# A change to a kernel

A Trainium2 kernel in raw Bass. Each change is traced through the code before it is run; then its result is given, and at the end why.

## The inputs

From the reference program:

~~~python
D_MODEL = 1024
BATCH = 1
SEQ = 512
DEPTH = 1
HEAD_DIM = 64
ATTN_GROUPS = ((128, 1), (512, 4), (2048, 16))
ATTN_HEADS_PER_GROUP = 4
ATTN_HEADS = ATTN_HEADS_PER_GROUP * len(ATTN_GROUPS)
ATTN_WIDTH = ATTN_HEADS * HEAD_DIM
ATTN_OUT_WIDTH = ATTN_HEADS_PER_GROUP * HEAD_DIM
ATTN_BLOCK = 128
ROPE_THETA = 500000.0
ROPE_DIM = HEAD_DIM // 4
RWKV_HEADS = D_MODEL // HEAD_DIM
RWKV_WIDTH = RWKV_HEADS * HEAD_DIM
DECAY_LORA = 64
ICLR_LORA = 64
GATE_LORA = 128
D_FF = 4 * D_MODEL
NORM_EPS = 1e-6
GN_EPS = 64e-5
NEG_INF = -1e30
SPLITS = (ATTN_WIDTH, ATTN_WIDTH, ATTN_WIDTH,
          RWKV_WIDTH, RWKV_WIDTH, RWKV_WIDTH,
          DECAY_LORA, ICLR_LORA, GATE_LORA,
          D_MODEL, D_MODEL)
ATTN_QKV_WIDTH = 3 * ATTN_WIDTH
SHIFT_WIDTH = 3 * RWKV_WIDTH + DECAY_LORA + ICLR_LORA + GATE_LORA
IN_WIDTH = sum(SPLITS)
DEPTH_2 = 2
PLE_DIM = 256
Q_BLOCK = 128
EPS = 1e-6
MLA_HEADS = 8
MLA_Q_RANK = 256
MLA_KV_RANK = 128
MLA_NOPE = 64
MLA_ROPE = 32
def setup_inputs(seed=0):
    out = dict(first_inputs(seed))
    for name, value in second_inputs(seed + 1).items():
        if name != "x":
            out[name + "_2"] = value
    return out
def setup_inputs(seed=0):
    import zlib
    import numpy as np
    out = dict(_drawn_inputs(seed))
    spreads = {}
    factors = {'norm_ffn_pre': 3.283,
     'iclr_a0': 5.085,
     'gn_w': 3.936,
     'gn_b': 5.45,
     'g_q_lora_2': 8.0,
     'g_kv_lora_2': 6.906,
     'g_mla_q_2': 8.0,
     'g_mla_k_2': 8.0,
     'g_diff_q_2': 4.142,
     'g_diff_k_2': 4.327,
     'lam_q1_2': 3.19,
     'lam_q2_2': 8.0,
     'lam_k2_2': 4.911,
     'g_win_q_2': 8.0,
     'g_win_k_2': 8.0,
     'conv_b_2': 4.649,
     'g_ple_in_2': 5.987}
    for name, (base, spread) in spreads.items():
        noise = np.random.default_rng([zlib.crc32(name.encode()), seed]).standard_normal(out[name].shape)
        drawn = base * np.exp(spread * noise) if base else spread * noise
        out[name] = jnp.asarray(drawn.astype(out[name].dtype))
    for name, factor in factors.items():
        out[name] = (out[name] * factor).astype(out[name].dtype)
    return out
~~~

## The kernel

This version passes the check below. Parts that the changes do not touch are left out, as marked.

~~~python
from contextlib import ExitStack
import numpy as np
import concourse.bass as bass
from concourse import mybir
F32 = mybir.dt.float32
F32R = mybir.dt.float32r
I32 = mybir.dt.int32
ALU = mybir.AluOpType
ACT = mybir.ActivationFunctionType
AX = mybir.AxisListType.X
P = 128
T = 512
NQ = T // P
D = 1024
KD = D // P
TILES = 8
RAW = 2
SPLIT = 2
BANKS = 4
ARENA = 45
AH, HD = 12, 64
# ... lines 22 to 29 left out
MH, NOPE, ROPE, MV = 8, 64, 32, 64
MQ = NOPE + ROPE
QR, KVR = 256, 128
DH, DV = 4, 128
WH, WKV = 8, 2
# ... lines 35 to 38 left out
ADA_N = 2 * D
# ... lines 40 to 45 left out
G_WIN = (1, 6, 1, 0)
LAG_MLA, LAG_DIFF, LAG_WIN = 2, 4, 2
SLOPES = [2.0 ** (-8.0 * (n + 1) / (DH + WH)) for n in range(DH + WH)]
# ... lines 49 to 54 left out
def tile_of(name, layer, row, col, rows=P, cols=P, at_row=0, at_col=0):
    return (name, layer, row, rows, col, cols, at_row, at_col)
def weight_plan():
    plan = []
    def mat(tag, name, layer, col, k=KD, row=0):
        for t in range(k):
            plan.append((tag, [tile_of(name, layer, row + t * P, col)]))
# ... lines 62 to 111 left out
    for l in range(LAYERS):
# ... lines 113 to 117 left out
        c0 = QR + KVR + ROPE
        gates = c0 + 3 * 512 + 512 + 256
# ... lines 120 to 145 left out
        for t in range(KD):
            for n in range(4):
                plan.append(("dv", [tile_of("w_in_2", l, t * P, c0 + 1024 + n * P)]))
        gate(1, G_DIFF[0], KD - G_DIFF[0])
        branch(1)
        for n in range(4):
            mat("sqk", "w_in_2", l, c0 + 1536 + n * P)
        for kv in range(WKV):
# ... lines 154 to 161 stand in the diff
        for n in range(4, KD):
            mat("out2", "w_out_2", l, n * P)
        for n in range(KD):
            mat("ple", "w_ple_proj_2", l, n * P, k=2)
        def up2(g):
            for n in hidden_group(g):
                mat("gate_up", "w_ffn_gate_2", l, n * P)
# ... lines 169 to 187 left out
    at, n = {}, 0
# ... lines 189 to 191 left out
        at[name] = n
# ... lines 193 to 212 left out
    row, col = i[:, None], i[None, :]
# ... lines 214 to 251 left out
    for at, d in ((M_MOD4, 4), (M_MOD16, 16)):
# ... lines 253 to 256 left out
class Signals:
    def __init__(self, nc, ctx):
        self.nc, self.ctx, self.of = nc, ctx, {}
    def __getitem__(self, name):
        if name not in self.of:
            self.of[name] = self.ctx.enter_context(self.nc.semaphore(name))
# ... lines 263 to 265 left out
        self.eng, self.sem, self.last = eng, sem, step
# ... lines 267 to 271 left out
    def up(self, name):
        self.raised[name] = self.raised.get(name, 0) + 1
        self.last = name
        return 1
    def own(self):
        return self.value(self.last, self.raised[self.last])
    def due(self, name, n=1):
        self.seen[name] = self.seen.get(name, 0) + n
        return self.value(name, self.seen[name])
# ... lines 281 to 303 left out
class Buffers:
    def __init__(self, nc, ctx, ncols, cols):
        def sb(name, shape, dt=F32):
            return ctx.enter_context(nc.sbuf_tensor(name, shape, dt))
# ... lines 308 to 322 left out
        self.col = sb("col", [P, 192])
# ... lines 324 to 326 left out
        self.psum = {"a": ctx.enter_context(nc.psum_tensor("psum_a", [P, BANKS, T], F32)),
                     "d": ctx.enter_context(nc.psum_tensor("psum_d", [P, BANKS, T], F32))}
# ... lines 329 to 333 left out
        ar, art = self.ar, self.art
# ... lines 335 to 357 left out
        self.R_Z, self.R_TN = (ar(a).rearrange("p (u t) -> p u t", u=8) for a in (29, 30))
        self.R_TW = self.plain[:, 6].rearrange("p (u t) -> p u t", u=8)
# ... lines 360 to 369 left out
        self.L_V, self.L_O = (ar(a, 4).rearrange("p (q n) -> p q n", q=NQ) for a in (16, 20))
        self.L_C, self.L_S, self.L_E, self.L_P = art(8, 3), art(24, 2), art(26, 4), art(30, 2)
        self.L_X, self.L_OT = art(24, 8), art(20, 4)
        self.L_PT = [[(slots(ar(4 * m + 2 * i, 2)),) for i in range(2)] for m in range(2)]
        self.L_GATE = [self.plain[:, at + n] for at in (0, KD) for n in range(BW // P, KD)]
        self.L_BIAS, self.L_E6 = self.plain[:, 2 * KD:2 * KD + 2], self.plain[:, 2 * KD + 2:]
        self.L_KRQ, self.L_ROWS = self.plain[:, 2 * KD + 3], (art(2, 2), self.L_E6[:, 0:2])
        band = self.L_E6.rearrange("p n t -> p (n t)").rearrange("p (b s t) -> p b s t", b=4, t=2 * P)
        self.L_PTW = [[(band[:, 2 * m + i],) for i in range(2)] for m in range(2)]
# ... lines 379 to 385 stand in the diff
        self.L_DW_TMP = art(32, 4)
        self.F_U, self.F_C, self.F_A, self.F_F = art(3, 2), ar(5), ar(6), ar(7)
    def ar(self, at, n=1, width=None):
        w = width if width is not None else n * T
        return self.arena[:, at * T:at * T + w]
    def art(self, at, n):
        return self.ar(at, n).rearrange("p (n t) -> p n t", n=n)
    def pc(self, name, k=0, l=None):
        at = (self.cols[name] if l is None else self.cols[name, l]) + k
        return self.par[:, at:at + 1]
    def pcs(self, name, n, l=None):
        at = self.cols[name] if l is None else self.cols[name, l]
# ... lines 398 to 401 left out
        self.std, self.inv = b.ar(base + 3), b.ar(base + 4)
# ... lines 403 to 405 left out
        self.ring, self.n, self.ps, self.full, self.free = ring, n, ps, full, free
class Pe(Counts):
    def __init__(self, eng, sem, b, plan):
        super().__init__(eng, sem, "pe_step")
        self.b, self.plan, self.at, self.old_block = b, plan, 0, False
# ... lines 411 to 419 left out
    def taken(self, tile):
        return self.value("full_" + tile.ring, tile.n + 1 + BANKS)
    def new_block(self):
        return self.at % TILES == 0
    def take(self, tag, n=1):
# ... lines 425 to 429 left out
        s, c0 = (t // TILES) % SPLIT, (t % TILES) * P
        self.at = t + n
# ... lines 432 to 449 left out
        pe.eng.matmul(dst, wh, lo(t), start=False, stop=False)
        m = pe.eng.matmul(dst, wl, hi(t), start=False, stop=t == k - 1)
    return m
def pe_features(pe, ring, tag, act, k=KD, ready=None):
    tl = pe.tile(ring)
    pe.eng.wait_ge(tl.free, pe.emptied(tl))
    pe_product(pe, tl.ps, tag, *act, k, ready).then_inc(tl.full, pe.up("full_" + ring))
    return tl
# ... lines 458 to 517 left out
    pe.eng.wait_ge(pe.sem["free_a"], pe.value("full_a", n0 + 1))
# ... lines 519 to 532 left out
    after = pe.b.psum["d"][:, pe.opened["d"] % BANKS, 0:2 * P]
# ... lines 534 to 548 left out
        at = 188 + tiles[q].n % BANKS
# ... lines 550 to 559 left out
def pe_turned(pe, srcs):
    tl = pe.tile("a")
    pe.eng.wait_ge(tl.free, pe.emptied(tl))
    for q, s in enumerate(srcs):
        m = pe.eng.transpose(tl.ps[:, q * P:(q + 1) * P], s, pe.b.ident)
    m.then_inc(tl.full, pe.up("full_a"))
    return tl
def pe_gate(pe, n=1):
    for _ in range(n):
        pe_features(pe, "a", "gate2", of(pe.b.h_hi, pe.b.h_lo))
def halves_at(p, n_pairs, gates):
    n, at = 2 * gates, p - 1
# ... lines 572 to 575 left out
        half, at = pe.gate_half, pe.at
# ... lines 577 to 592 left out
def pe_attention(pe, units, lag=2, extra=None, late=None):
# ... lines 594 to 622 left out
def pe_rows(pe, steps, extra=None):
# ... lines 624 to 655 left out
        self.square = square
        self.scores, self.v, self.width, self.s, self.e, self.pt, self.o = scores, v, width, s, e, pt, o
        self.ready, self.masks, self.dist, self.sink, self.least = ready, masks, dist, sink, least
        self.neg_lam, self.scale = neg_lam, scale
class Row:
    def __init__(self, scores, x, blocks, pt, scale=None, masks=None, dist=None, least=None):
        self.scores, self.x, self.blocks, self.pt = scores, x, blocks, pt
        self.scale, self.masks, self.dist, self.least = scale, masks, dist, least
class Step:
    def __init__(self, rows, products, pt, out, whole, sink=None):
        self.rows, self.products, self.pt = rows, products, pt
# ... lines 667 to 676 left out
def step_of(n0, m, old, both, new, row, v, out, whole, pt, sink=None):
# ... lines 678 to 684 left out
    products = [([v(i, keys[k]) for i in range(2)], k, q0, q0 + nq) for k, q0, nq in order]
# ... lines 686 to 707 left out
def steps_mla(b, half):
    steps = []
    for f in range(2):
        for m in range(2):
            def row(n, i, q, mine, pt):
                h = 2 * f + i
                return Row([(b.L_Q[0:MQ, h, q * P:(q + 1) * P], b.L_K[0:MQ, h])], b.L_X[:, n % 8], mine, pt,
                           scale=b.col[:, NQ * h + q:NQ * h + q + 1])
# ... lines 716 to 721 left out
def units_diff(b, neg_lam):
    units = []
    for h in range(DH):
        for i in range(NQ):
            dist = b.L_D[:, i]
            for m in range(2):
                n, t, r = len(units), h, slice(m * HD, m * HD + HD)
                units.append(Unit([(b.L_Q[r, t, i * P:(i + 1) * P], b.L_K[r, t])],
                                  [b.L_V[:, kt, h * DV:(h + 1) * DV] for kt in range(NQ)] if m else [], DV,
                                  b.L_S[:, n % 2], b.L_E6[:, n % 6], b.L_P[:, n // 2 % 2], ready="p_ready",
                                  dist=dist, scale=SLOPES[WH + h], neg_lam=neg_lam,
                                  square=(b.L_BIAS[:, 0, 0:DV], b.col[:, 100 + NQ * i + h:101 + NQ * i + h]),
# ... lines 734 to 760 left out
def of(hi, lo, at=0):
# ... lines 762 to 808 left out
class PeChain:
# ... lines 810 to 832 left out
    def second(self, c):
        pe = self.pe
        pe.eng.wait_ge(self.w.free, pe.taken(self.w))
        tl = pe.tile("a")
        pe.eng.wait_ge(tl.free, pe.emptied(tl))
        for r, u in self.heads(c):
            m = pe.eng.matmul(tl.ps[:, r], self.TF[:, u], self.W[:, r], start=True, stop=True)
        m.then_inc(tl.full, pe.up("full_a"))
        self.u = tl
    def third(self, c):
        pe, b = self.pe, self.b
        pe.eng.wait_ge(self.u.free, pe.taken(self.u))
        if c < NQ - 1:
            new = self.new = pe.tile("d")
            pe.eng.wait_ge(new.free, pe.emptied(new))
            pe.eng.matmul(new.ps[:, 0:P], b.R_BN[:, c], self.U, start=True, stop=False)
            pe.eng.matmul(new.ps[:, 0:P], b.R_KN[:, c], b.R_VN[:, c], start=False, stop=True)\
                .then_inc(new.full, pe.up("full_d"))
        tl = pe.tile("a")
        pe.eng.wait_ge(tl.free, pe.emptied(tl))
        if c:
            pe.eng.matmul(tl.ps[:, 0:P], self.state, self.AR[:, c, 1], start=True, stop=False)
        for r, u in self.heads(c):
            pe.eng.matmul(tl.ps[r, 0:P], self.U[:, r], b.R_LM[:, u, 1], start=c == 0, stop=False)
            m = pe.eng.matmul(tl.ps[r, 0:P], b.R_VN[:, c, r], b.R_LM[:, u, 3], start=False, stop=True)
        m.then_inc(tl.full, pe.up("full_a"))
        pe.output = tl
# ... lines 860 to 878 left out
def pe_rwkv(pe, j, chain):
    b = pe.b
    H, AR, TF, LT = of(b.h_hi, b.h_lo), b.R_AR[j % 2], b.R_TF[j % 2], b.R_LM[:, :, 0]
# ... lines 882 to 902 left out
    def products(lhsT, rhs):
        tiles = [pe.tile("d") for _ in range(2)]
        pe.eng.wait_ge(tiles[1].free, pe.emptied(tiles[1]))
        for v in range(4):
            for n, (row, out) in enumerate(((0, 0), (1, 1), (0, 1), (1, 0))):
                m = pe.eng.matmul(tiles[row].ps[ROWS[out], v * HD:(v + 1) * HD], lhsT(v, row, out), rhs(v, row, out),
                                  start=True, stop=True)
                if v == 3 and n >= 2:
                    m.then_inc(tiles[row].full, pe.up("full_d"))
        return tiles[1]
    def block(t, v, row, out):
        return t[ROWS[row], 2 * v + out]
# ... lines 915 to 929 left out
    for k in range(1, 6):
# ... lines 931 to 933 left out
        else:
            pe.eng.wait_ge(normal.free, pe.taken(normal))
        z = products(lambda v, row, out: LT[ROWS[row], 2 * v + out, ROWS[row]], lambda *at: block(b.R_TN, *at))
        inverse = pe_turned(pe, [b.R_TN[:, 2 * v:2 * v + 2].rearrange("p u t -> p (u t)") for v in range(4)])
# ... lines 938 to 943 left out
        if k in (2, 4) and not more:
            pe_features(pe, "a", "gate", H)
# ... lines 946 to 960 stand in the diff
    pe.eng.wait_ge(normal.free, pe.taken(normal))
    z = corner(lower, lambda u: LT[upper, u, lower], lambda u: b.R_TN[upper, u])
    last = diagonal(b.R_TN)
    maps = pe_rwkv_maps(pe, j, (2, 3))
    pe.eng.wait_ge(last.free, pe.taken(last))
    pe.eng.wait_ge(z.free, pe.taken(z))
    last = corner(upper, lambda u: b.R_Z[lower, u], lambda u: TF[lower, u, HD:])
# ... lines 968 to 970 left out
def pe_head_sums(pe, last, which, srcs, shared=None):
    if last:
        pe.eng.wait_ge(last.free, pe.taken(last))
    tl = pe.tile("a")
    pe.eng.wait_ge(tl.free, pe.emptied(tl))
    for g, src in enumerate(srcs):
        m = pe.eng.matmul(tl.ps[32 * g:32 * g + 32], which, src, start=True, stop=shared is None)
    if shared is not None:
        for g in range(len(srcs)):
            m = pe.eng.matmul(tl.ps[32 * g:32 * g + 32], which, shared, start=False, stop=True)
    m.then_inc(tl.full, pe.up("full_a"))
def pe_head_spread(pe, rows, n, width):
    pe.eng.wait_ge(pe.sem["head_inv"], pe.due("head_inv"))
    tiles = [pe.tile("d") for _ in range(n)]
    pe.eng.wait_ge(tiles[-1].free, pe.emptied(tiles[-1]))
    for g, tl in enumerate(tiles):
        part = slice(32 * g, 32 * g + 32)
        pe.eng.matmul(tl.ps[0:width], pe.b.spread[part, 0:width], rows[part], start=True, stop=True)\
            .then_inc(tl.full, pe.up("full_d"))
def pe_heads(pe, tag, n, v_tag, v_n, spread_at, gates):
    b, H = pe.b, of(pe.b.h_hi, pe.b.h_lo)
    which = b.pair[:, HD - 16:HD + 16]
    for k in range(4):
        q_last = pe_features(pe, "a", tag, H)
    for k in range(n - 1):
# ... lines 996 to 1001 stand in the diff
    v = pe_tokens(pe, "a", v_tag, v_n, H, between={spread_at: lambda: pe_head_spread(pe, b.L_ROWS[1][:, 1], n, P)})
    pe.eng.wait_ge(pe.sem["heads_ready"], pe.due("heads_ready", 2))
    pe.eng.wait_ge(v.free, pe.taken(v))
def pe_mla_inputs(pe):
# ... lines 1006 to 1008 left out
    pe.eng.wait_ge(c[3].free, pe.taken(c[3]))
# ... lines 1010 to 1024 left out
def pe_mla_heads(pe, half):
# ... lines 1026 to 1033 left out
    for n in range(4):
        pe.eng.wait_ge(tiles[n].free, pe.taken(tiles[n]))
# ... lines 1036 to 1045 left out
    pe.eng.wait_ge(pe.sem["heads_ready"], pe.due("heads_ready"))
    pe.eng.wait_ge(v.free, pe.taken(v))
# ... lines 1048 to 1057 left out
def pe_layer(pe, l):
    b = pe.b
    H = of(b.h_hi, b.h_lo)
# ... lines 1061 to 1071 left out
    pe_gate(pe, G_MLA[2])
    pe_skip_pad(pe)
    pe_branch(pe)
    pe_heads(pe, "dqk", 4, "dv", 4, 4, G_DIFF[0])
# ... lines 1076 to 1082 stand in the diff
    pe_four(pe, "d", "out2", H, "act_lo")
    for n in range(4, KD):
        pe_features(pe, "d", "out2", H)
    def ple(n):
        for _ in range(n):
            pe_features(pe, "a", "ple", of(b.s_hi, b.s_lo), 2)
# ... lines 1089 to 1094 left out
    def up(n_hidden):
        for n in range(2 * n_hidden):
            pe_features(pe, "a", "gate_up", H)
# ... lines 1098 to 1106 left out
    at, opened = pe.at, dict(pe.opened)
# ... lines 1108 to 1112 left out
    last = len(hidden_group(NG2 - 1))
# ... lines 1114 to 1120 left out
def pe_program(eng, sig, b, plan):
    pe = Pe(eng, sig, b, plan)
    H, O = of(b.h_hi, b.h_lo), of(b.o_hi, b.o_lo)
# ... lines 1124 to 1162 left out
    chain = None
    for j in range(KD):
        chain = pe_rwkv(pe, j, chain)
# ... lines 1166 to 1184 left out
    def up():
        for n in range(4):
            pe_features(pe, "a", "up1", H)
# ... lines 1188 to 1193 left out
    at, opened = pe.at, dict(pe.opened)
# ... lines 1195 to 1208 left out
        super().__init__(eng, sem, "act_step")
        self.b, self.n, self.counts = b, 0, {}
        self.gate, self.gate_half = 0, 0
    def bank(self):
        self.n += 1
        return self.b.psum["a"][:, (self.n - 1) % BANKS]
# ... lines 1215 to 1237 left out
        a.eng.wait_ge(a.sem["full_a"], a.due("full_a"))
# ... lines 1239 to 1241 left out
        .then_inc(a.sem["act_step"], a.up("act_step"))
# ... lines 1243 to 1245 left out
        a.eng.sem_inc(a.sem["free_a"], a.up("free_a"))
    act_scaled(a, N, range(KD), dst, bias)
def act_root(a, width):
    a.eng.wait_ge(a.sem["full_a"], a.due("full_a"))
    a.eng.activation(a.b.col[:, 176:180], a.bank()[:, 0:NQ], ACT.Sqrt, bias=a.b.eps, scale=1.0 / width)\
        .then_inc(a.sem["free_a"], a.up("free_a"))
# ... lines 1252 to 1269 left out
    a.eng.wait_ge(a.sem["full_a"], a.due("full_a"))
    a.eng.wait_ge(a.sem[a.last], a.own())
    a.eng.activation(a.b.R_U[:, n % 2, 1:], a.bank(), ACT.Copy).then_inc(a.sem["free_a"], a.up("free_a"))
# ... lines 1273 to 1276 left out
    a.eng.wait_ge(a.sem["full_a"], a.due("full_a"))
    a.eng.wait_ge(a.sem[a.last], a.own())
    a.eng.activation(b.R_SW, a.bank(), ACT.Sigmoid, bias=b.pc("decay_w0", j))\
        .then_inc(a.sem["free_a"], a.up("free_a"))
    a.eng.wait_ge(a.sem["full_a"], a.due("full_a"))
    a.eng.wait_ge(a.sem[a.last], a.own())
    a.eng.activation(b.R_AA, a.bank(), ACT.Sigmoid, bias=b.pc("iclr_a0", j)).then_inc(a.sem["free_a"], a.up("free_a"))
# ... lines 1284 to 1293 left out
            .then_inc(a.sem["act_step"], a.up("act_step"))
    a.eng.wait_ge(a.sem[a.last], a.own())
    a.eng.activation(b.R_PB[:, :, 0], plus, ACT.Exp).then_inc(a.sem["act_step"], a.up("act_step"))
    a.eng.wait_ge(a.sem[a.last], a.own())
    a.eng.activation(b.col[:, 168:172], minus, ACT.Exp).then_inc(a.sem["act_step"], a.up("act_step"))
# ... lines 1299 to 1306 left out
    a.eng.activation(b.R_KK, b.R_K, ACT.Square, scale=b.pc("k_k", j)).then_inc(a.sem["kk_sq"], a.up("kk_sq"))
def act_rwkv_length(a):
    b = a.b
    a.eng.wait_ge(a.sem["full_a"], a.due("full_a"))
    a.eng.wait_ge(a.sem[a.last], a.own())
    a.eng.activation(b.R_SW, a.bank(), ACT.Sqrt).then_inc(a.sem["free_a"], a.up("free_a"))
# ... lines 1313 to 1315 left out
    a.eng.wait_ge(a.sem["full_a"], a.due("full_a"))
    a.eng.wait_ge(a.sem[a.last], a.own())
    a.eng.activation(dst, a.bank(), ACT.Sigmoid).then_inc(a.sem["free_a"], a.up("free_a"))
# ... lines 1319 to 1321 left out
    a.eng.wait_ge(a.sem["full_a"], a.due("full_a"))
    a.eng.wait_ge(a.sem[a.last], a.own())
    a.eng.activation(dst, a.bank()[:, 0:P], ACT.Copy).then_inc(a.sem["free_a"], a.up("free_a"))
# ... lines 1325 to 1328 left out
    a.eng.wait_ge(a.sem["full_a"], a.due("full_a"))
    a.eng.wait_ge(a.sem[a.last], a.own())
    a.eng.activation(b.R_G[j % 3], a.bank(), ACT.Copy).then_inc(a.sem["free_a"], a.up("free_a"))
# ... lines 1332 to 1338 left out
        a.eng.wait_ge(a.sem["full_a"], a.due("full_a"))
        a.eng.wait_ge(a.sem[a.last], a.own())
        a.eng.activation(b.R_TW, a.bank().rearrange("p (u t) -> p u t", u=8), ACT.Copy).then_inc(a.sem["free_a"], a.up("free_a"))
# ... lines 1342 to 1360 left out
        a.eng.wait_ge(a.sem["full_a"], a.due("full_a"))
        a.eng.wait_ge(a.sem[a.last], a.own())
        a.eng.activation(dst, a.bank().rearrange("p (c n) -> p c n", c=NQ), ACT.Copy)\
            .then_inc(a.sem["free_a"], a.up("free_a"))
# ... lines 1365 to 1367 left out
        a.eng.wait_ge(a.sem["full_a"], a.due("full_a"))
        a.eng.wait_ge(a.sem[a.last], a.own())
        a.eng.activation(dst, a.bank()[part].rearrange("p (u t) -> p u t", u=8), ACT.Copy)\
            .then_inc(a.sem["free_a"], a.up("free_a"))
# ... lines 1372 to 1374 left out
    a.eng.wait_ge(a.sem["full_a"], a.due("full_a"))
    a.eng.wait_ge(a.sem[a.last], a.own())
    a.eng.activation(a.b.G_SG[n], a.bank(), ACT.Sigmoid).then_inc(a.sem["free_a"], a.up("free_a"))
# ... lines 1378 to 1386 left out
    a.eng.wait_ge(a.sem["full_a"], a.due("full_a"))
    a.eng.wait_ge(a.sem[a.last], a.own())
    a.eng.activation(b.R_STD, a.bank(), ACT.Sqrt, bias=b.gn_eps, scale=1.0 / HD)\
        .then_inc(a.sem["free_a"], a.up("free_a"))
# ... lines 1391 to 1415 left out
def act_gate(a, n=1):
    b = a.b
    for _ in range(n):
        if a.gate == 0 and a.counts["merged"] > 0:
            a.eng.wait_ge(a.sem["merged"], a.value("merged", a.counts["merged"]))
        a.eng.wait_ge(a.sem["full_a"], a.due("full_a"))
        a.eng.wait_ge(a.sem[a.last], a.own())
        a.eng.activation(b.L_GATE[a.gate], a.bank(), ACT.Copy).then_inc(a.sem["free_a"], a.up("free_a"))
        a.gate += 1
# ... lines 1425 to 1428 left out
        a.eng.wait_ge(a.sem["full_a"], a.due("full_a"))
        a.eng.wait_ge(a.sem[a.last], a.own())
        a.eng.activation(b.L_GATE[a.gate][:, cols], a.bank()[:, cols], ACT.Copy).then_inc(a.sem["free_a"], a.up("free_a"))
# ... lines 1432 to 1439 left out
def act_rows(a, steps, high, gates=None, hold=False):
    b, pairs = a.b, [st.rows[2 * q:2 * q + 2] for st in steps for q in range(2)]
    for p in range(len(pairs) + 4):
        if 0 <= p - 1 < len(pairs):
            for u in pairs[p - 1]:
                a.eng.wait_ge(a.sem["s_ready"], a.due("s_ready"))
# ... lines 1446 to 1455 left out
        if 0 <= p - 2 < len(pairs):
            for u in pairs[p - 2]:
                for k, dst in u.pt:
                    a.eng.wait_ge(a.sem["full_a"], a.due("full_a"))
                    a.eng.wait_ge(a.sem[a.last], a.own())
                    a.eng.activation(dst, a.bank()[:, 0:dst.shape[1] * P].rearrange("p (k t) -> p k t", t=P), ACT.Copy)\
                        .then_inc(a.sem["free_a"], a.up("free_a"))
        for f in range(len(steps) // 2):
# ... lines 1464 to 1468 left out
            a.eng.activation(high(f), steps[2 * f].whole, ACT.Copy).then_inc(a.sem["act_hi"], a.up("act_hi"))
def act_attention(a, units, lag=2, gates=0):
    n_units = len(units)
# ... lines 1472 to 1478 stand in the diff
            a.eng.wait_ge(a.sem[a.last], a.own())
            a.eng.activation(u.e, u.s, ACT.Exp, bias=u.neg, scale=1.0 if u.scale is None else u.scale, accum_out=u.sum)\
                .then_inc(a.sem["e_done"], a.up("e_done"))
        act_gate_halves(a, s % 2 * halves_at(s // 2, n_units // 2, gates))
        if 0 <= s - lag < n_units and units[s - lag].v:
            u = units[s - lag]
            for b0 in range(0, len(u.v), 4):
                w = min(4, len(u.v) - b0) * P
                a.eng.wait_ge(a.sem["full_a"], a.due("full_a"))
# ... lines 1488 to 1493 stand in the diff
    a.eng.activation(dst[0:rows], a.bank()[0:rows], ACT.Sqrt, bias=a.b.eps[0:rows], scale=1.0 / width)\
        .then_inc(a.sem["free_a"], a.up("free_a"))
    a.eng.wait_ge(a.sem[a.last], a.own())
    a.eng.sem_inc(a.sem[name], a.up(name))
def act_heads(a, n, v_width, gates):
    b = a.b
    for t in range(4):
        act_twice(a, b.L_Q[:, t], b.L_HQ[:, t], P)
    for t in range(n - 1):
# ... lines 1503 to 1508 stand in the diff
        a.eng.wait_ge(a.sem["full_a"], a.due("full_a"))
        a.eng.wait_ge(a.sem[a.last], a.own())
        a.eng.activation(b.L_V[:, q, 0:v_width], a.bank()[:, 0:v_width], ACT.Copy)\
            .then_inc(a.sem["free_a"], a.up("free_a"))
def act_twice(a, dst, sq, rows, gain=None):
    a.eng.wait_ge(a.sem["full_a"], a.due("full_a"))
    ps = a.bank()
    a.eng.wait_ge(a.sem[a.last], a.own())
    a.eng.activation(dst[0:rows], ps[0:rows], ACT.Identity, scale=1.0 if gain is None else gain[0:rows])\
        .then_inc(a.sem["act_step"], a.up("act_step"))
    a.eng.wait_ge(a.sem[a.last], a.own())
    a.eng.activation(sq[0:rows], ps[0:rows], ACT.Square).then_inc(a.sem["free_a"], a.up("free_a"))
def act_mla_inputs(a, l):
# ... lines 1522 to 1534 left out
    a.eng.sem_inc(a.sem["std"], a.up("std"))
    act_gate(a)
    for n in range(3):
        a.eng.wait_ge(a.sem["scaled"], a.due("scaled"))
        a.eng.activation(b.s_hi[:, n], b.L_CN[:, n], ACT.Copy).then_inc(a.sem["act_hi"], a.up("act_hi"))
# ... lines 1540 to 1566 left out
def act_turned(a, gain=None):
    b = a.b
    for f in range(4):
# ... lines 1570 to 1575 left out
        a.eng.activation(b.o_hi[:, f], b.L_E[:, f], ACT.Copy).then_inc(a.sem["act_hi"], a.up("act_hi"))
def act_gates(a, slots, square=None):
    base = a.counts["merged"]
    for n in range(KD):
# ... lines 1580 to 1583 left out
        a.eng.activation(slots[:, n % 2], a.bank(), ACT.Sigmoid).then_inc(a.sem["free_a"], a.up("free_a"))
        a.eng.wait_ge(a.sem[a.last], a.own())
        a.eng.sem_inc(a.sem["gate_ready"], a.up("gate_ready"))
# ... lines 1587 to 1593 left out
def act_layer(a, l, ins):
# ... lines 1595 to 1603 left out
    for half in range(2):
        act_mla_heads(a, l, half)
        if half == 0:
            a.eng.wait_ge(a.sem["full_a"], a.due("full_a"))
            a.eng.wait_ge(a.sem[a.last], a.own())
            a.eng.activation(b.col[:, 154:156], a.bank()[:, 0:2], ACT.Exp).then_inc(a.sem["free_a"], a.up("free_a"))
            a.eng.wait_ge(a.sem[a.last], a.own())
            a.eng.sem_inc(a.sem["lam_exp"], a.up("lam_exp"))
        act_rows(a, row_columns(steps_mla(b, half), b), lambda f: b.o_hi[:, 2 * half + f],
                 lambda p: act_gate_halves(a, G_MLA[1] * (p in MLA_HALVES)))
    act_gate(a, G_MLA[2])
# ... lines 1615 to 1621 stand in the diff
    a.eng.wait_ge(a.sem[a.last], a.own())
    a.eng.sem_inc(a.sem["out_std"], a.up("out_std"))
    act_gate(a, G_DIFF[2])
    act_turned(a, b.col[:, 143:144])
    act_gate(a, G_DIFF[3])
# ... lines 1627 to 1631 left out
    for n in range(KD):
        a.eng.wait_ge(a.sem["merged"], a.value("merged", a.counts["merged"] - KD + n + 1))
        a.eng.wait_ge(a.sem[a.last], a.own())
        a.eng.activation(b.h_hi[:, n], b.L_M[:, n], ACT.Copy).then_inc(a.sem["act_hi"], a.up("act_hi"))
    if 16 * (l + 1) > 0:
        a.eng.wait_ge(a.sem["pe_loaded"], a.value("pe_loaded", 16 * (l + 1)))
    for t in range(2):
        a.eng.wait_ge(a.sem[a.last], a.own())
        a.eng.activation(b.s_hi[:, t], b.L_PE[:, t], ACT.Copy).then_inc(a.sem["act_hi"], a.up("act_hi"))
    def ple(n0, n):
        for k in range(n0, n0 + n):
            a.eng.wait_ge(a.sem["full_a"], a.due("full_a"))
            a.eng.wait_ge(a.sem[a.last], a.own())
            a.eng.activation(b.Y8[:, k], a.bank(), ACT.Copy).then_inc(a.sem["free_a"], a.up("free_a"))
# ... lines 1646 to 1655 left out
    for n in range(FF2 // P):
        a.eng.wait_ge(a.sem["full_a"], a.due("full_a"))
        a.eng.wait_ge(a.sem[a.last], a.own())
        a.eng.activation(b.F_G[:, n % 2, 1:T + 1], a.bank(), ACT.Copy).then_inc(a.sem["free_a"], a.up("free_a"))
# ... lines 1660 to 1675 left out
def act_program(eng, sig, b, ins):
# ... lines 1677 to 1740 left out
    for n in range(KD):
        a.eng.wait_ge(a.sem["merged"], a.due("merged"))
        a.eng.wait_ge(a.sem[a.last], a.own())
        a.eng.activation(b.h_hi[:, n], b.G_M[:, n], ACT.Copy).then_inc(a.sem["act_hi"], a.up("act_hi"))
# ... lines 1745 to 1748 left out
    for n in range(FF1 // P):
# ... lines 1750 to 1753 left out
        a.eng.activation(b.F_R[:, n % 4], a.bank(), ACT.Relu).then_inc(a.sem["free_a"], a.up("free_a"))
        a.eng.wait_ge(a.sem[a.last], a.own())
        a.eng.activation(b.o_hi[:, n % 8], b.F_R[:, n % 4], ACT.Square).then_inc(a.sem["hid_hi"], a.up("hid_hi"))
# ... lines 1757 to 1766 left out
def row_columns(steps, b):
    for n, st in enumerate(steps):
        c = 32 + 8 * (n % 8)
        st.neg, st.inv, st.sunk = b.col[:, c:c + 4], b.col[:, c + 4:c + 8], b.col[:, 128 + 4 * (n % 2):132 + 4 * (n % 2)]
        for k, u in enumerate(st.rows):
            u.top, u.neg, u.sum = b.col[:, 120 + k:121 + k], st.neg[:, k:k + 1], st.inv[:, k:k + 1]
    return steps
def columns(units, b):
    for n, u in enumerate(units):
        c = 32 + 2 * (n % 32)
        u.top, u.neg, u.sum = b.col[:, 120 + n % 4:121 + n % 4], b.col[:, c:c + 1], b.col[:, c + 1:c + 2]
# ... lines 1778 to 1783 stand in the diff
        super().__init__(eng, sem, "dve_step")
        self.b, self.n, self.counts = b, 0, {}
    def bank(self):
        self.n += 1
        return self.b.psum["d"][:, (self.n - 1) % BANKS]
# ... lines 1789 to 1807 left out
def dve_inverse(v):
    v.eng.wait_ge(v.sem["std"], v.due("std"))
    v.eng.reciprocal(v.b.col[:, 188:192], v.b.col[:, 176:180]).then_inc(v.sem["norm_inv"], v.up("norm_inv"))
# ... lines 1811 to 1813 left out
def dve_spread_used(v):
    v.eng.wait_ge(v.sem[v.last], v.own())
    v.eng.sem_inc(v.sem["free_d"], v.up("free_d"))
def dve_norm_split(v, N, k, src, gain, hi, lo, bias=None, between=None, summed=False):
    inv = dve_norm(v, N, k, between, summed)
# ... lines 1819 to 1833 left out
def dve_norm_add(v, N, gain, last=None):
    b = v.b
    inv = dve_norm(v, N, KD, summed=True)
# ... lines 1837 to 1882 left out
def dve_ada_turn(v, r):
    b, n, c0 = v.b, ADA_N // P, v.b.cols["ada_b"]
# ... lines 1885 to 1950 left out
def dve_rwkv_state(v, j, c):
    b = v.b
    pre, own = b.R_WU[:, 4], b.R_WU[:, 5]
    new, old = b.R_WU[:, 2 + (c + 1) % 2], b.R_WU[:, 2 + c % 2]
    e = b.R_E[j % 2][:, c:c + 1]
    if c:
        v.eng.wait_ge(v.sem[v.last], v.own())
        v.eng.tensor_scalar(pre, old, e, None, ALU.mult).then_inc(v.sem["dve_step"], v.up("dve_step"))
        v.eng.wait_ge(v.sem["full_d"], v.due("full_d"))
        v.eng.wait_ge(v.sem[v.last], v.own())
        v.eng.scalar_tensor_tensor(own, v.bank()[:, 0:P], e, b.pair, ALU.mult, ALU.mult)\
            .then_inc(v.sem["dve_step"], v.up("dve_step"))
        v.eng.wait_ge(v.sem[v.last], v.own())
        v.eng.tensor_tensor(new, own, pre, ALU.add).then_inc(v.sem["free_d"], v.up("free_d"))
    else:
        v.eng.wait_ge(v.sem["full_d"], v.due("full_d"))
        v.eng.wait_ge(v.sem[v.last], v.own())
        v.eng.scalar_tensor_tensor(new, v.bank()[:, 0:P], e, b.pair, ALU.mult, ALU.mult)\
            .then_inc(v.sem["free_d"], v.up("free_d"))
def dve_rwkv_maps(v, chunks):
    b, mask3 = v.b, v.b.const[:, C_MASK4 + P:C_MASK4 + T]
    for c in chunks:
        for u in (c, NQ + c):
            v.eng.wait_ge(v.sem["full_d"], v.due("full_d"))
            v.eng.wait_ge(v.sem[v.last], v.own())
            v.eng.tensor_tensor(b.R_LM[:, u, 1:].rearrange("p m t -> p (m t)"), v.bank()[:, 0:3 * P], mask3, ALU.mult)\
                .then_inc(v.sem["free_d"], v.up("free_d"))
def dve_rwkv(v, j):
# ... lines 1979 to 1997 left out
    for us in (slice(0, 4), slice(4, 8)):
        v.eng.wait_ge(v.sem["full_d"], v.due("full_d"))
        v.eng.wait_ge(v.sem[v.last], v.own())
        v.eng.tensor_tensor(b.R_TN[:, us], v.bank()[:, 0:4 * HD].rearrange("p (u t) -> p u t", u=4), low1[:, us], ALU.mult)\
# ... lines 2002 to 2007 stand in the diff
            v.eng.wait_ge(v.sem["full_d"], v.due("full_d"))
            v.eng.wait_ge(v.sem[v.last], v.own())
            v.eng.tensor_tensor(every(b.R_Z, half), four(v.bank()), level, ALU.mult).then_inc(v.sem["free_d"], v.up("free_d"))
# ... lines 2011 to 2017 stand in the diff
                dve_rwkv_input(v, j + 1, step)
# ... lines 2019 to 2030 stand in the diff
            dve_rwkv_input(v, j + 1, k)
    if j < 2:
        v.eng.wait_ge(v.sem[v.last], v.own())
# ... lines 2034 to 2043 left out
def dve_rwkv_centered(v):
# ... lines 2045 to 2050 left out
    v.eng.sem_inc(v.sem["centered"], v.up("centered"))
def dve_rwkv_normed(v, j):
    b = v.b
    v.eng.wait_ge(v.sem["gn_std"], v.due("gn_std"))
    v.eng.wait_ge(v.sem[v.last], v.own())
    v.eng.reciprocal(b.R_STD, b.R_STD).then_inc(v.sem["dve_step"], v.up("dve_step"))
    v.eng.wait_ge(v.sem[v.last], v.own())
    v.eng.scalar_tensor_tensor(b.R_YC, b.R_YC, b.pc("gn_w", j), b.R_STD, ALU.mult, ALU.mult)\
        .then_inc(v.sem["dve_step"], v.up("dve_step"))
# ... lines 2060 to 2072 left out
def dve_rows(v, steps, high, low, extra=None, hold=False):
    b, pairs, base = v.b, [st.rows[2 * q:2 * q + 2] for st in steps for q in range(2)], v.counts.get("e_done", 0)
    for p in range(len(pairs) + 5):
# ... lines 2076 to 2112 left out
        if p % 2 == 0 and 0 <= p // 2 - 2 < len(steps):
# ... lines 2114 to 2120 left out
            if p % 4 == 2:
                v.eng.wait_ge(v.sem[v.last], v.own())
                v.eng.sem_inc(v.sem["o_turned"], v.up("o_turned"))
# ... lines 2124 to 2131 left out
def dve_attention(v, us, lag=2, extra=None, late=None):
# ... lines 2133 to 2135 left out
    for s in range(len(us) + lag + 1 + late_by):
        if s < len(us):
# ... lines 2138 to 2145 left out
            at, least = 0, FLOOR if u.least is None else u.least
            for m in parts:
                w = m.shape[1]
                v.eng.wait_ge(v.sem["full_d"], v.due("full_d"))
                v.eng.wait_ge(v.sem[v.last], v.own())
# ... lines 2151 to 2173 stand in the diff
            v.eng.wait_ge(v.sem[v.last], v.own())
            v.eng.scalar_tensor_tensor(u1.e, u1.e, u1.inv, u0.e, ALU.mult, ALU.add)\
                .then_inc(v.sem["p_ready"], v.up("p_ready"))
        if 0 <= s - lag - 1 - late_by < len(us) and us[s - lag - 1 - late_by].v:
            u = us[s - lag - 1 - late_by]
            if u.ready == "p_ready":
                v.eng.wait_ge(v.sem["full_d"], v.due("full_d"))
                v.eng.wait_ge(v.sem[v.last], v.own())
# ... lines 2182 to 2189 stand in the diff
                    v.eng.tensor_tensor(u.sum, u.sum, u.sunk, ALU.add).then_inc(v.sem["dve_step"], v.up("dve_step"))
                v.eng.wait_ge(v.sem[v.last], v.own())
                v.eng.reciprocal(u.inv, u.sum).then_inc(v.sem["dve_step"], v.up("dve_step"))
                v.eng.wait_ge(v.sem["full_d"], v.due("full_d"))
                v.eng.wait_ge(v.sem[v.last], v.own())
                v.eng.tensor_scalar(u.o, v.bank()[:, 0:u.width], u.inv, None, ALU.mult)\
# ... lines 2196 to 2208 left out
def dve_head_inverse(v, rows):
    v.eng.wait_ge(v.sem["head_std"], v.due("head_std"))
    v.eng.wait_ge(v.sem[v.last], v.own())
    v.eng.reciprocal(rows, rows).then_inc(v.sem["head_inv"], v.up("head_inv"))
def dve_heads(v, heads, n):
    b = v.b
    for part, at, rows in ((heads[0:4], 0, P), (heads[4:], 1, 32 * n)):
# ... lines 2216 to 2222 left out
        v.eng.sem_inc(v.sem["heads_ready"], v.up("heads_ready"))
# ... lines 2224 to 2231 left out
def dve_mla_inputs(v, l):
# ... lines 2233 to 2240 left out
    for n in range(4):
        if n in (0, 2):
            v.eng.wait_ge(v.sem["full_d"], v.due("full_d"))
        if n < 3:
            if n != 1:
                inv = v.bank()
# ... lines 2247 to 2350 left out
def dve_layer(v, l):
# ... lines 2352 to 2382 left out
                .then_inc(v.sem["dve_step"], v.up("dve_step"))
    dve_branch(v, True)
# ... lines 2385 to 2392 stand in the diff
    v.eng.wait_ge(v.sem[v.last], v.own())
    v.eng.tensor_tensor(b.L_O.rearrange("p q (h n) -> p (q h) n", h=DH), b.L_O.rearrange("p q (h n) -> p (q h) n", h=DH), ss.unsqueeze(2).to_broadcast([P, NQ * DH, DV]), ALU.mult)\
        .then_inc(v.sem["dve_step"], v.up("dve_step"))
    v.eng.wait_ge(v.sem[v.last], v.own())
    v.eng.sem_inc(v.sem["o_done"], v.up("o_done"))
# ... lines 2398 to 2410 left out
    for n in range(KD):
# ... lines 2412 to 2415 left out
        v.eng.sem_inc(v.sem["x_ready"], v.up("x_ready"))
# ... lines 2417 to 2446 left out
    for grp in range(groups + 1):
        if grp < groups:
            for n in hidden_group(grp):
# ... lines 2450 to 2452 left out
                if n == 3:
                    inv = dve_spread(v)
# ... lines 2455 to 2640 left out
def build(nc, ins, out, plan):
    blocks = len(plan) // TILES
    cols, ncols = param_columns()
    with ExitStack() as ctx:
# ... lines 2645 to 2651 left out
        block = ctx.enter_context(nc.Block())
# ... lines 2653 to 2766 left out
~~~

## The check

Each version is built for the chip and then run in the instruction-level simulator with its race detector on. The run must end, and the outputs must be finite and agree with the reference within bounds. A version can fail by a data race, a semaphore race, a deadlock, NaN or inf, wrong values, a read of memory that it has not written, or a refusal by the build. The simulator fills memory that was never written with NaN and refuses most reads of bytes that still belong to an earlier tile. The race detector takes semaphore waits and drains, with what follows from them, as order. Queue order serves between TensorE's matmuls and transposes, except in the row-tile case below; on another engine it does not order a compute instruction's write after an earlier compute instruction's read, whatever the distance. It also counts as data races, when nothing orders them, two engines on one PSUM bank and 32-partition quadrant, reads included; two matmuls from different row tiles of one tiling mode into one bank and quadrant; and two Pool instructions in which different Q7 cores both read or both write the same 16 partitions, the cores being counted from each operand's start partition. A wait on an engine's compute instruction covers its earlier compute instructions. Most reads of SBUF or PSUM bytes last written under another tensor's name are refused, padding included.

## Change 1, to the kernel above

~~~diff
--- before.py
+++ after.py
@@ -154,8 +154,8 @@
             for t in range(KD):
                 plan.append(("sqk", [tile_of("w_in_2", l, t * P, c0 + 2048 + kv * HD, cols=HD, at_col=i * HD)
                                      for i in range(2)]))
+        mat("sv", "w_in_2", l, c0 + 1536 + 640)
         gate(2, 0, G_WIN[0])
-        mat("sv", "w_in_2", l, c0 + 1536 + 640)
         gate(2, G_WIN[0], KD - G_WIN[0])
         branch(2)
         four("out2", [("w_out_2", l, n * P) for n in range(4)])
@@ -379,7 +379,7 @@
         self.L_D = ar(32, 4).rearrange("p (q n) -> p q n", q=NQ)
         self.L_DW = ar(36, 3).rearrange("p (q n) -> p q n", q=NQ)
         self.L_CQ, self.L_CN = art(24, 4), art(28, 3)
-        self.L_HQ = art(24, 8)
+        self.L_HQ, self.L_VT = art(24, 8), ar(30)
         self.L_COS, self.L_SIN, self.L_KR, self.L_PE, self.L_POS = ar(39), ar(40), ar(41), art(42, 2), ar(44)
         self.F_G = ar(0, width=2 * 514).rearrange("p (s n) -> p s n", s=2)
         self.F_SG = art(8, 2)
@@ -946,15 +946,16 @@
         if k == 5:
             if j:
                 pe_rwkv_mean(pe)
+        if c is not None:
+            chain.second(c)
+            chain.third(c)
+        pe.eng.wait_ge(inverse.free, pe.taken(inverse))
+        pe.eng.wait_ge(z.free, pe.taken(z))
+        normal = products(lambda *at: block(b.R_TW, *at), lambda *at: block(b.R_Z, *at))
+        if k == 5:
             for src in (b.R_V, b.R_BH, b.R_KH):
                 turned = pe_turned(pe, [src[:, q * P:(q + 1) * P] for q in range(NQ)])
             pe_rwkv_maps(pe, j, (0, 1))
-        pe.eng.wait_ge(inverse.free, pe.taken(inverse))
-        pe.eng.wait_ge(z.free, pe.taken(z))
-        normal = products(lambda *at: block(b.R_TW, *at), lambda *at: block(b.R_Z, *at))
-        if c is not None:
-            chain.second(c)
-            chain.third(c)
         if k == 3 and more:
             pe_rwkv_length(pe)
     upper, lower = ROWS
@@ -996,6 +997,17 @@
         pe_features(pe, "a", tag, H)
     pe_head_sums(pe, q_last, which, [b.L_HQ[:, t] for t in range(4)])
     k_last = pe_features(pe, "a", tag, H)
+    if v_n == 1:
+        v = pe_features(pe, "a", v_tag, H)
+        pe_head_spread(pe, b.L_ROWS[1][:, 0], 4, P)
+        pe_head_sums(pe, k_last, which, [b.L_HQ[:, 4 + t] for t in range(n)])
+        pe_gate(pe, gates)
+        pe_head_spread(pe, b.L_ROWS[1][:, 1], n, P)
+        pe.eng.wait_ge(v.free, pe.taken(v))
+        v = pe_turned(pe, [b.L_VT[:, q * P:(q + 1) * P] for q in range(NQ)])
+        pe.eng.wait_ge(pe.sem["heads_ready"], pe.due("heads_ready", 2))
+        pe.eng.wait_ge(v.free, pe.taken(v))
+        return
     pe_gate(pe, gates)
     pe_head_spread(pe, b.L_ROWS[1][:, 0], 4, P)
     pe_head_sums(pe, k_last, which, [b.L_HQ[:, 4 + t] for t in range(n)])
@@ -1076,7 +1088,7 @@
     pe_attention(pe, units_diff(b, None), LAG_DIFF, extra=lambda s: pe_gate_halves(pe, s % 2 * halves_at(s // 2, 16, G_DIFF[1])))
     pe_turn_out(pe, *G_DIFF[2:])
     pe_branch(pe)
-    pe_heads(pe, "sqk", 2, "sv", 1, 6, G_WIN[0])
+    pe_heads(pe, "sqk", 2, "sv", 1, None, G_WIN[0])
     pe_rows(pe, row_columns(steps_win(b, l), b), lambda p: pe_gate_halves(pe, halves_at(p, 16, G_WIN[1])))
     pe_gate(pe, G_WIN[2] + G_WIN[3])
     pe_branch(pe)
@@ -1472,7 +1484,8 @@
     for s in range(n_units + lag + 1):
         if 0 <= s - 1 < n_units:
             u = units[s - 1]
-            a.eng.wait_ge(a.sem["s_ready"], a.due("s_ready"))
+            if s % 2:
+                a.eng.wait_ge(a.sem["s_ready"], a.due("s_ready"))
             if u.sink is not None:
                 a.eng.wait_ge(a.sem[a.last], a.own())
                 a.eng.activation(u.sunk, u.sink, ACT.Exp, bias=u.neg).then_inc(a.sem["act_step"], a.up("act_step"))
@@ -1488,6 +1501,15 @@
                 a.eng.wait_ge(a.sem[a.last], a.own())
                 a.eng.activation(u.pt[:, b0 * P:b0 * P + w], a.bank()[:, 0:w], ACT.Copy)\
                     .then_inc(a.sem["free_a"], a.up("free_a"))
+        if 0 <= s - lag - 3 and units[s - lag - 3].v:
+            act_output_square(a, units[s - lag - 3])
+    for u in units[-2:]:
+        if u.v:
+            act_output_square(a, u)
+def act_output_square(a, u):
+    a.eng.wait_ge(a.sem["o_written"], a.due("o_written"))
+    a.eng.wait_ge(a.sem[a.last], a.own())
+    a.eng.activation(u.square[0], u.o, ACT.Square, accum_out=u.square[1]).then_inc(a.sem["act_step"], a.up("act_step"))
 def act_head_root(a, dst, rows, width, name):
     a.eng.wait_ge(a.sem["full_a"], a.due("full_a"))
     a.eng.wait_ge(a.sem[a.last], a.own())
@@ -1503,6 +1525,17 @@
         act_twice(a, b.L_K[:, t], b.L_HQ[:, 4 + t], P)
     act_head_root(a, b.L_ROWS[1][:, 0], P, HD, "head_std")
     act_twice(a, b.L_K[:, n - 1], b.L_HQ[:, 3 + n], P)
+    if v_width == P:
+        a.eng.wait_ge(a.sem["full_a"], a.due("full_a"))
+        a.eng.wait_ge(a.sem[a.last], a.own())
+        a.eng.activation(b.L_VT, a.bank(), ACT.Copy).then_inc(a.sem["free_a"], a.up("free_a"))
+        act_head_root(a, b.L_ROWS[1][:, 1], 32 * n, HD, "head_std")
+        act_gate(a, gates)
+        a.eng.wait_ge(a.sem["full_a"], a.due("full_a"))
+        a.eng.wait_ge(a.sem[a.last], a.own())
+        a.eng.activation(b.L_V[:, :, 0:P], a.bank().rearrange("p (q n) -> p q n", q=NQ), ACT.Copy)\
+            .then_inc(a.sem["free_a"], a.up("free_a"))
+        return
     act_gate(a, gates)
     act_head_root(a, b.L_ROWS[1][:, 1], 32 * n, HD, "head_std")
     for q in range(NQ):
@@ -1615,7 +1648,6 @@
     act_sigmoids(a)
     act_heads(a, 4, T, G_DIFF[0])
     act_attention(a, columns(units_diff(b, None), b), LAG_DIFF, gates=G_DIFF[1])
-    a.eng.wait_ge(a.sem["out_squares"], a.due("out_squares"))
     a.eng.wait_ge(a.sem[a.last], a.own())
     a.eng.activation(b.col[:, 100:116], b.col[:, 100:116], ACT.Sqrt, bias=b.eps, scale=1.0 / DV)\
         .then_inc(a.sem["act_step"], a.up("act_step"))
@@ -1778,6 +1810,9 @@
         u.inv, u.sunk = b.col[:, 124 + n % 4:125 + n % 4], b.col[:, 128 + n % 8:129 + n % 8]
         if u.neg_lam is not None:
             u.inv = b.col[:, n % 32:n % 32 + 1]
+        if n % 2:
+            u.two_top, u.two_inv = b.col[:, 119 + n % 4:121 + n % 4], b.col[:, n % 32 - 1:n % 32 + 1]
+            u.two_neg, u.two_sum = b.col[:, c - 2:c + 2:2], b.col[:, c - 1:c + 3:2]
     return units
 class Dve(Counts):
     def __init__(self, eng, sem, b):
@@ -2002,6 +2037,8 @@
             .then_inc(v.sem["free_d"], v.up("free_d"))
     v.eng.wait_ge(v.sem[v.last], v.own())
     v.eng.tensor_tensor(b.R_TN, b.R_TN, eye, ALU.add).then_inc(v.sem["t_ready"], v.up("t_ready"))
+    if j >= 2:
+        dve_rwkv_normed(v, j - 2)
     for k in range(1, 6):
         level = v.each(b.const[:, C_LEVEL + (k - 1) * HD:C_LEVEL + k * HD], 4)
         for half in range(2):
@@ -2011,7 +2048,6 @@
         if k == 2 and more:
             dve_rwkv_input(v, j + 1, 2)
         if k == 2 and j >= 2:
-            dve_rwkv_normed(v, j - 2)
             dve_rwkv_mixed(v, j - 2)
         if k == 4 and more:
             for step in (4, 8, 9):
@@ -2019,12 +2055,13 @@
         if k == 5:
             if j:
                 dve_rwkv_centered(v)
-            dve_rwkv_maps(v, (0, 1))
         for half in range(2):
             dst = every(b.R_TN, half)
             v.eng.wait_ge(v.sem["full_d"], v.due("full_d"))
             v.eng.wait_ge(v.sem[v.last], v.own())
             v.eng.tensor_tensor(dst, dst, four(v.bank()), ALU.add).then_inc(v.sem["free_d"], v.up("free_d"))
+        if k == 5:
+            dve_rwkv_maps(v, (0, 1))
         if j and k < NQ:
             dve_rwkv_state(v, j - 1, k - 1)
         if k in (1, 3) and more:
@@ -2151,23 +2188,15 @@
                 v.eng.tensor_tensor_reduce(out=u.s[:, at:at + w], in0=v.bank()[:, 0:w], in1=m, scale=1.0, scalar=least, op0=ALU.add, op1=ALU.max, accum_out=u.top)\
                     .then_inc(v.sem["free_d"], v.up("free_d"))
                 at, least = at + w, u.top
-            v.eng.wait_ge(v.sem[v.last], v.own())
-            if u.scale is None or u.dist is not None:
-                v.eng.tensor_scalar(u.neg, u.top, -1.0 if u.scale is None else -u.scale, None, ALU.mult)\
-                    .then_inc(v.sem["s_ready"], v.up("s_ready"))
-            else:
-                v.eng.tensor_scalar(u.neg, u.top, -1.0, u.scale, ALU.mult, ALU.mult)\
-                    .then_inc(v.sem["s_ready"], v.up("s_ready"))
-            if extra:
-                extra(s)
+            if s % 2:
+                v.eng.wait_ge(v.sem[v.last], v.own())
+                v.eng.tensor_scalar(u.two_neg, u.two_top, -u.scale, None, ALU.mult).then_inc(v.sem["s_ready"], v.up("s_ready"))
         if 0 <= s - 2 < len(us) and us[s - 2].ready == "p_ready" and us[s - 2].v:
             u0, u1 = us[s - 3], us[s - 2]
             if base + s - 1 > 0:
                 v.eng.wait_ge(v.sem["e_done"], v.value("e_done", base + s - 1))
             v.eng.wait_ge(v.sem[v.last], v.own())
-            v.eng.reciprocal(u0.inv, u0.sum).then_inc(v.sem["dve_step"], v.up("dve_step"))
-            v.eng.wait_ge(v.sem[v.last], v.own())
-            v.eng.reciprocal(u1.inv, u1.sum).then_inc(v.sem["dve_step"], v.up("dve_step"))
+            v.eng.reciprocal(u1.two_inv, u1.two_sum).then_inc(v.sem["dve_step"], v.up("dve_step"))
             v.eng.wait_ge(v.sem[v.last], v.own())
             v.eng.scalar_tensor_tensor(u1.inv, u1.inv, u1.neg_lam, u0.sum, ALU.mult, ALU.mult)\
                 .then_inc(v.sem["dve_step"], v.up("dve_step"))
@@ -2182,8 +2211,7 @@
                 v.eng.tensor_scalar(u.o, v.bank()[:, 0:u.width], us[s - lag - 2 - late_by].inv, None, ALU.mult)\
                     .then_inc(v.sem["free_d"], v.up("free_d"))
                 v.eng.wait_ge(v.sem[v.last], v.own())
-                v.eng.tensor_tensor_reduce(out=u.square[0], in0=u.o, in1=u.o, scale=1.0, scalar=0.0, op0=ALU.mult, op1=ALU.add, accum_out=u.square[1])\
-                    .then_inc(v.sem["dve_step"], v.up("dve_step"))
+                v.eng.sem_inc(v.sem["o_written"], v.up("o_written"))
             else:
                 if u.sink is not None:
                     v.eng.wait_ge(v.sem[v.last], v.own())
@@ -2385,8 +2413,6 @@
     dve_heads(v, diff_heads(b, l), 4)
     dve_attention(v, columns(units_diff(b, nlam), b), LAG_DIFF)
     ss = b.col[:, 100:116]
-    v.eng.wait_ge(v.sem[v.last], v.own())
-    v.eng.sem_inc(v.sem["out_squares"], v.up("out_squares"))
     v.eng.wait_ge(v.sem["out_std"], v.due("out_std"))
     v.eng.wait_ge(v.sem[v.last], v.own())
     v.eng.reciprocal(ss, ss).then_inc(v.sem["dve_step"], v.up("dve_step"))
~~~

### Trace

1. Hunks, in order.
- Plan: the `sv` mat now comes before `gate(2, 0, G_WIN[0])`.
- Buffers: new `L_VT = ar(30)`.
- `pe_rwkv`: `chain.second(c)` and `chain.third(c)` move ahead of `normal = products(...)`. At `k == 5` the turns and maps (0, 1) move after it. Rings a and d.
- `pe_heads`: a `v_n == 1` branch computes V as features and then turns it. The call passes `None` for `spread_at`.
- `act_attention`: `s_ready` is waited for at odd `s` only, and squares move to ACT behind `o_written`.
- `act_heads`: a `v_width == P` branch. `out_squares` is gone.
- `columns`: pair slices `two_top`, `two_inv`, `two_neg`, `two_sum`.
- `dve_rwkv`: `dve_rwkv_normed` moves ahead of the k loop, and maps (0, 1) move after the TN halves.
- `dve_attention`: paired negation and reciprocal. The square becomes a `sem_inc`.

2. Plan against PE for the window heads. The plan holds q (4 x 8 tiles), kv (2 x 8), `sv` (8), then one gate. PE takes four q, one k, `k_last`, `v` with KD = 8, then `pe_gate(pe, 1)`. The tags agree.

3. Ring a in the window heads. PE fills q0..q3, k0, sums, k1, v, sums, gate, turned. ACT takes four `act_twice`, one, root, one, the VT copy, root, `act_gate`, the V copy. The order is equal. The `act_heads` call for the window is left out; a width of P is consistent with `v_n` 1.

4. Is `L_VT` written before it is read? ACT writes it with `then_inc(free_a)`, and PE runs `wait_ge(v.free, pe.taken(v))` before `pe_turned`. Slot 30 was also `L_P`, read by PE in the diff attention. ACT's wait for v's `full_a` comes from a later matmul, and matmuls complete in program order, so those reads are finished. With n = 2, `L_HQ` uses slots 24 to 29 only. Temporaries inside `dve_heads` are not printed.

5. Pair slices. For n = 1: top 120:122, inv 0:2, c = 34, neg 32 and 34, sum 33 and 35. For n = 3: top 122:124. For n = 31: c = 94, neg 92 and 94, sum 93 and 95, inv 30:32. Each pair matches its unit columns. `-u.scale` matches the removed branch, since diff units have `dist`.

6. `s_ready` counts. DVE raises it at s = 1, 3, .., 31, which is 16. ACT waits at s = 1, 3, .., 31, also 16. Unit 1 at s = 2 needs no wait of its own, because the pair negation follows both reductions. Can this deadlock? At s = 3 DVE needs `e_done` 2, and ACT reaches that after `s_ready` 1. It cannot on the printed lines; 2138 to 2145 are unseen.

7. `o_written`. DVE raises it for units 1, 3, .., 31, 16 times. ACT at s = 7..36 looks at units 0..29 and squares 15; the tail adds unit 31. DVE writes unit k at s = k + 6, needing ACT only to about k + 5, while ACT waits at k + 7. ACT's Sqrt follows its own squares, and DVE rewrites `L_O` only after `out_std`. This closes without `out_squares`.

8. RWKV ring d. Does the fill order still equal DVE's reading order? `third(c)` opens a d tile when `c < NQ - 1`: `new = self.new = pe.tile("d")`. `products` opens two. DVE's `bank()` simply advances `self.n`. For each k, DVE takes two banks for Z, two for TN (`tensor_tensor(dst, dst, four(v.bank()), ALU.add)`), and then `if j and k < NQ: dve_rwkv_state(v, j - 1, k - 1)` takes one. The old PE order was z, z, normal, normal, new, which matches with c = k - 1.

9. New order at j = 1, k = 1, with n the next d tile after z. PE fills tile n with `new` (B^T U + K^T V, columns 0:P), and n + 1 and n + 2 with `normal`. The DVE hunk moves maps at k = 5 only; the state call stays after the TN halves. So TN half 0 reads tile n, the state product plus stale columns 128:256. TN half 1 reads n + 1, which is half 0's product. The state reads n + 2, a TN product. The c assignment line is left out, but the three state reads at k = 1, 2, 3 fix where the old order opened those tiles. At j = 0 the DVE guard `if j` skips the state, so TN stays clean there.

10. Does a wait catch the swap? `full_d` is only a count: n + 1, n + 2, n + 3 are each met by the tile in the bank read. DVE frees the same count, and the PSUM reads stay ordered. Does PE read the new state early? The state write gives `free_d` n + 3 + BANKS. PE's next `wait_ge(normal.free, pe.taken(normal))` is for `normal`, tile n + 2, so it needs that same count. The swap therefore shows no hang or race here; `first` is not printed.

11. Maps at k = 5. PE does normal and then maps; DVE does the TN halves and then maps. Equal. At k = 4 and 5 no `new` tile is opened, so only k = 1, 2, 3 are swapped, for every j from 1 to 7.

12. Size of the damage. TN at j = 1 gains unmasked state entries of order one. Each later level forms Z from L·TN and adds TW·Z, which is quadratic in TN, so the error roughly squares through k = 5 and the corner products. U of that pair then feeds a larger `new` into TN of j = 2, which is squared again five times. Over seven pairs fp32 overflow looks likely, and inf minus inf or inf times a zero mask gives NaN. If the first garbage is small, the result stays finite and wrong.

13. `dve_rwkv_normed(v, j - 2)` now waits for `gn_std` before the k loop. PE's place for the variance is left out, so a hang is neither shown nor excluded.

14. Weighing. The ring d mismatch is certain on every schedule and corrupts the inverse and the state. The attention and window-head edits close. The forecast is a failure by values, more likely by blowing up to inf or NaN in the compounded inverses than by staying finite.

Verdict before the run: it produces NaN or inf (chance of passing: 4 in 100).

### Result

The version produced NaN or inf.

~~~text
NonfiniteError: psum_d has 8 nan elements, 0.048828125%
~~~

## Trying a fix

Step 9 found this fault. The 8 NaN elements in psum_d are 0.048828125% of 16384, a 128 by 128 view, which is likely the state call's read, fed by the corrupted inverse. Moving `dve_rwkv_state` before the TN halves matches the new PE order.

~~~diff
--- before.py
+++ after.py
@@ -2056,4 +2056,6 @@
             if j:
                 dve_rwkv_centered(v)
+        if j and k < NQ:
+            dve_rwkv_state(v, j - 1, k - 1)
         for half in range(2):
             dst = every(b.R_TN, half)
@@ -2063,6 +2065,4 @@
         if k == 5:
             dve_rwkv_maps(v, (0, 1))
-        if j and k < NQ:
-            dve_rwkv_state(v, j - 1, k - 1)
         if k in (1, 3) and more:
             dve_rwkv_input(v, j + 1, k)
~~~

At k = 1, 2, 3 DVE now reads `new`, then the two `normal` tiles, as PE fills them; counts stay equal. The state call waits only for a tile that PE fills before `normal`, so it adds no cycle. Risks are the left-out `first`, whose wait for the state is unseen, and the earlier `dve_rwkv_normed`, which a NaN may have hidden. A pass is likelier than not. Chance of passing: 82 in 100.

The patched version passed the check.

The pass confirms the state call before the TN additions and shows no hang from `first` or the earlier `dve_rwkv_normed` in the simulator; no chip ran it. The patch cures the fault and keeps PE's new order. It gives up nothing that this order left open: PE fills the state product's tile before the two `normal` tiles, and matmuls complete in program order, so the state product is there before either TN product. Putting `normal = products(...)` back before `chain.second(c)` would be another place, at the cost of that part of the change. The reading of the 8 NaN elements as the state call's read stays likely, not shown.

## Why change 1 failed

Ring d pairs PE's tiles with DVE's `bank()` calls by order alone, since `bank()` only advances a counter and `full_d` is only a count; the rule comes from the code. Before the change PE's `products` preceded `third`, matching DVE. A chip would be harmed too: the same banks would be read in the same wrong order, giving wrong or non-finite results.

The trace in hindsight. Steps 8 and 9 decided it, and they hold. Recounted, the pair columns in step 5, the 16 `s_ready` in step 6 and the 15 + 1 squares in step 7 hold too.

Step 9 inferred c from the state reads, since its assignment is left out. Step 10 did not see every wait at the next level's head. Step 12's order-one entries and overflow were an estimate; the message confirms NaN, not the path.

The pass of the patched version, which keeps every other edit, settles in the simulator the doubts of step 3 (width), step 4 (temporaries of `dve_heads`), step 6 (unseen lines) and step 13 (`gn_std`).

To carry over. When a change reorders the tile openings on one ring, or the consumer's reads of them, write out the order of fills and of the consumer's `bank()` calls for each setting of the guards that can occur, because counting semaphores do not notice two swapped tiles.
